# Order of the last-column gain step and the row-norm step in the Vector engine's `transition`, shared by the output projections and the FFNs

A Trainium2 kernel in raw Bass, reviewed for correctness before it was run.

## The reference

~~~python
import math
import jax, jax.numpy as jnp
from jax import lax
import numpy as np
D_MODEL = 2048
BATCH = 1
SEQ = 256
DEPTH = 2
HEAD_DIM = 128
A_WIDTH = D_MODEL // 2
A_GROUPS = A_WIDTH // 128
CHUNK = 128
B_HEADS = (D_MODEL // 2) // HEAD_DIM
B_WIDTH = B_HEADS * HEAD_DIM
DILATED_PAIRS = ((128, 1), (512, 4), (2048, 16))
ATT_BLOCK = 128
C_HEADS = D_MODEL // HEAD_DIM
C_WIDTH = C_HEADS * HEAD_DIM
D_FF = 4 * D_MODEL
N_EVEN = (DEPTH + 1) // 2
N_ODD = DEPTH // 2
RMS_EPS = 1e-6
LN_EPS = 1e-5
kernel_name = "hybrid_gmlp_dilated_stickbreak_trunk"
def rmsnorm(x, g):
    xf = x.astype(jnp.float32)
    y = xf * lax.rsqrt(jnp.mean(xf * xf, axis=-1, keepdims=True) + RMS_EPS)
    return (y * g.astype(jnp.float32)).astype(x.dtype)
def layernorm(x, g, b):
    xf = x.astype(jnp.float32)
    mu = jnp.mean(xf, axis=-1, keepdims=True)
    var = jnp.mean(jnp.square(xf - mu), axis=-1, keepdims=True)
    y = (xf - mu) * lax.rsqrt(var + LN_EPS)
    return (y * g.astype(jnp.float32) + b.astype(jnp.float32)).astype(x.dtype)
def alibi_slopes(n):
    return jnp.exp2(-8.0 * (jnp.arange(n, dtype=jnp.float32) + 1.0) / n)
def spatial_gating_unit(u, v, ln_g, ln_b, w_s, b_s):
    bsz, t, _ = v.shape
    v = layernorm(v, ln_g, ln_b)
    vg = v.reshape(bsz, t // CHUNK, CHUNK, A_GROUPS, A_WIDTH // A_GROUPS)
    w = jnp.tril(w_s).astype(v.dtype)
    mixed = jnp.einsum('gij,bcjgd->bcigd', w, vg) + b_s.T.astype(v.dtype)[None, None, :, :, None]
    return u * mixed.reshape(bsz, t, A_WIDTH)
def dilated_branch(q, k, v, window, dilation, slopes):
    bsz, t, h, dh = q.shape
    blk = ATT_BLOCK
    win_sub = window // dilation
    period = dilation * blk
    tp = -(-t // period) * period
    pad = tp - t
    sub_len = tp // dilation
    nb = sub_len // blk
    def to_sub(a):
        a = jnp.pad(a, ((0, 0), (0, pad), (0, 0), (0, 0)))
        a = a.reshape(bsz, sub_len, dilation, h, dh).transpose(0, 2, 3, 1, 4)
        return a.reshape(bsz, dilation, h, nb, blk, dh)
    qs, ks, vs = to_sub(q), to_sub(k), to_sub(v)
    def with_prev(a):
        prev = jnp.concatenate([jnp.zeros_like(a[:, :, :, :1]), a[:, :, :, :-1]], axis=3)
        return jnp.concatenate([prev, a], axis=4)
    kw, vw = with_prev(ks), with_prev(vs)
    s = jnp.einsum('brhnqe,brhnke->brhnqk', qs, kw).astype(jnp.float32)
    qi = jnp.arange(blk)[:, None]
    kj = jnp.arange(2 * blk)[None, :]
    dist = qi + blk - kj
    band = (dist >= 0) & (dist <= win_sub)
    first = (jnp.arange(nb) == 0)[:, None, None] & (kj < blk)[None]
    valid = band[None] & ~first
    bias = -slopes[:, None, None] * (dist * dilation).astype(jnp.float32)[None]
    s = s + bias[None, None, :, None]
    s = jnp.where(valid[None, None, None], s, -jnp.inf)
    m = jnp.max(s, axis=-1, keepdims=True)
    p = jnp.exp(s - m)
    den = jnp.sum(p, axis=-1, keepdims=True)
    o = jnp.einsum('brhnqk,brhnke->brhnqe', p, vw.astype(jnp.float32)) / den
    lse = (m + jnp.log(den))[..., 0]
    o = o.reshape(bsz, dilation, h, sub_len, dh).transpose(0, 3, 1, 2, 4).reshape(bsz, tp, h, dh)[:, :t]
    lse = lse.reshape(bsz, dilation, h, sub_len).transpose(0, 3, 1, 2).reshape(bsz, tp, h)[:, :t]
    return o, lse
def dilated_mixture(q, k, v):
    slopes = alibi_slopes(q.shape[2])
    outs, lses = [], []
    for window, dilation in DILATED_PAIRS:
        o, lse = dilated_branch(q, k, v, window, dilation, slopes)
        outs.append(o)
        lses.append(lse)
    wts = jax.nn.softmax(jnp.stack(lses, axis=0), axis=0)
    o = jnp.sum(wts[..., None] * jnp.stack(outs, axis=0), axis=0)
    return o.astype(q.dtype)
def gmlp_dilated_layer(h, w_in, ln_g, ln_b, w_s, b_s, w_out):
    bsz, t, _ = h.shape
    z = h @ w_in
    u, va, q, k, vb = jnp.split(z, [A_WIDTH, 2 * A_WIDTH, 2 * A_WIDTH + B_WIDTH, 2 * A_WIDTH + 2 * B_WIDTH], axis=-1)
    a_out = spatial_gating_unit(jax.nn.gelu(u, approximate=False), jax.nn.gelu(va, approximate=False), ln_g, ln_b, w_s, b_s)
    q = q.reshape(bsz, t, B_HEADS, HEAD_DIM) * (HEAD_DIM ** -0.5)
    k = k.reshape(bsz, t, B_HEADS, HEAD_DIM)
    vb = vb.reshape(bsz, t, B_HEADS, HEAD_DIM)
    b_out = dilated_mixture(q, k, vb).reshape(bsz, t, B_WIDTH)
    return jnp.concatenate([a_out, b_out], axis=-1) @ w_out
def stick_breaking_attention(q, k, v):
    bsz, h, t, dh = q.shape
    nb = t // ATT_BLOCK
    qb = q.reshape(bsz, h, nb, ATT_BLOCK, dh).transpose(2, 0, 1, 3, 4)
    kpos = jnp.arange(t)
    def block(args):
        qblk, start = args
        z = jnp.einsum('bhqe,bhke->bhqk', qblk, k).astype(jnp.float32)
        qpos = start + jnp.arange(ATT_BLOCK)
        causal = kpos[None, :] < qpos[:, None]
        log_1m_beta = jnp.where(causal, jax.nn.log_sigmoid(-z), 0.0)
        rev = lax.cumsum(log_1m_beta, axis=3, reverse=True)
        excl = jnp.concatenate([rev[..., 1:], jnp.zeros_like(rev[..., :1])], axis=-1)
        a = jnp.where(causal, jnp.exp(jax.nn.log_sigmoid(z) + excl), 0.0)
        return jnp.einsum('bhqk,bhke->bhqe', a.astype(v.dtype), v)
    o = lax.map(block, (qb, jnp.arange(nb) * ATT_BLOCK))
    return o.transpose(1, 0, 3, 2, 4).reshape(bsz, t, h * dh)
def stick_breaking_layer(h, w_in, w_out):
    bsz, t, _ = h.shape
    q, k, v = jnp.split(h @ w_in, 3, axis=-1)
    def heads(a):
        return a.reshape(bsz, t, C_HEADS, HEAD_DIM).transpose(0, 2, 1, 3)
    o = stick_breaking_attention(heads(q) * (HEAD_DIM ** -0.5), heads(k), heads(v))
    return o @ w_out
def squared_relu_mlp(h, w1, w2):
    return jnp.square(jax.nn.relu(h @ w1)) @ w2
def setup_inputs(seed: int = 0) -> dict:
    key = jax.random.key(seed)
    ks = jax.random.split(key, 16)
    f32 = jnp.float32
    def nrm(k, shape, scale):
        return jax.random.normal(k, shape, f32) * scale
    def gain(k, shape):
        return 1.0 + 0.02 * jax.random.normal(k, shape, f32)
    return {
        "x": jax.random.normal(ks[0], (BATCH, SEQ, D_MODEL), f32),
        "norm_pre_mix": gain(ks[1], (DEPTH, D_MODEL)),
        "norm_post_mix": gain(ks[2], (DEPTH, D_MODEL)),
        "norm_pre_ffn": gain(ks[3], (DEPTH, D_MODEL)),
        "norm_post_ffn": gain(ks[4], (DEPTH, D_MODEL)),
        "ab_w_in": nrm(ks[5], (N_EVEN, D_MODEL, 2 * A_WIDTH + 3 * B_WIDTH), D_MODEL ** -0.5),
        "sgu_ln_g": gain(ks[6], (N_EVEN, A_WIDTH)),
        "sgu_ln_b": nrm(ks[7], (N_EVEN, A_WIDTH), 0.02),
        "sgu_w": nrm(ks[8], (N_EVEN, A_GROUPS, CHUNK, CHUNK), CHUNK ** -0.5),
        "sgu_b": 1.0 + nrm(ks[9], (N_EVEN, A_GROUPS, CHUNK), 0.1),
        "ab_w_out": nrm(ks[10], (N_EVEN, A_WIDTH + B_WIDTH, D_MODEL), (A_WIDTH + B_WIDTH) ** -0.5),
        "sb_w_in": nrm(ks[11], (N_ODD, D_MODEL, 3 * C_WIDTH), D_MODEL ** -0.5),
        "sb_w_out": nrm(ks[12], (N_ODD, C_WIDTH, D_MODEL), C_WIDTH ** -0.5),
        "ffn_w1": nrm(ks[13], (DEPTH, D_MODEL, D_FF), D_MODEL ** -0.5),
        "ffn_w2": nrm(ks[14], (DEPTH, D_FF, D_MODEL), D_FF ** -0.5),
    }
def reference(x, norm_pre_mix, norm_post_mix, norm_pre_ffn, norm_post_ffn,
              ab_w_in, sgu_ln_g, sgu_ln_b, sgu_w, sgu_b, ab_w_out,
              sb_w_in, sb_w_out, ffn_w1, ffn_w2):
    for layer in range(DEPTH):
        h = rmsnorm(x, norm_pre_mix[layer])
        i = layer // 2
        if layer % 2 == 0:
            y = gmlp_dilated_layer(h, ab_w_in[i], sgu_ln_g[i], sgu_ln_b[i], sgu_w[i], sgu_b[i], ab_w_out[i])
        else:
            y = stick_breaking_layer(h, sb_w_in[i], sb_w_out[i])
        x = x + rmsnorm(y, norm_post_mix[layer])
        h = rmsnorm(x, norm_pre_ffn[layer])
        y = squared_relu_mlp(h, ffn_w1[layer], ffn_w2[layer])
        x = x + rmsnorm(y, norm_post_ffn[layer])
    return x
_drawn_inputs = setup_inputs
def setup_inputs(seed=0):
    import zlib
    import numpy as np
    out = dict(_drawn_inputs(seed))
    spreads = {}
    factors = {'norm_post_mix': 2.941,
     'norm_pre_ffn': 3.245,
     'norm_post_ffn': 10.363,
     'sgu_ln_g': 6.931,
     'sgu_ln_b': 7.124}
    for name, (base, spread) in spreads.items():
        noise = np.random.default_rng([zlib.crc32(name.encode()), seed]).standard_normal(out[name].shape)
        drawn = base * np.exp(spread * noise) if base else spread * noise
        out[name] = __import__('jax').numpy.asarray(drawn.astype(out[name].dtype))
    for name, factor in factors.items():
        out[name] = (out[name] * factor).astype(out[name].dtype)
    return out
~~~

## The kernel before

This version passed the check below.

Parts that the change does not touch are left out, as marked.

~~~python
from contextlib import ExitStack
import numpy as np
import concourse.bass as bass
from concourse import mybir
F32 = mybir.dt.float32
F32R = mybir.dt.float32r
ALU = mybir.AluOpType
ACT = mybir.ActivationFunctionType
AX = mybir.AxisListType
P = 128
T = 256
TB = T // P
D = 2048
KT = D // P
NC = 512
TICKS = KT // 2
QUARTERS = 4
RING = 4
A_W = D // 2
GROUPS = A_W // P
LAYERS = 2
POWERS_TO_X = (1, 3, 4, 5)
X_BANK = (6, 7, 4, 5, 2, 3, 6, 7)
DFF = 4 * D
FGROUPS = DFF // D
HG = 4
L0_HEADS = 8
L1_GROUPS = 4
SCALE = float(P) ** -0.5
RMS_EPS = 1e-6
LN_EPS = 1e-5
TRI = 3 * P
FAR = 1e30
ROW_HALVES = [(b, slice(h * D // 2, (h + 1) * D // 2)) for b in range(TB) for h in range(2)]
X_PARTS = 4
U_IN0, U_OUT0, U_FFN0, U_IN1, U_OUT1, U_FFN1, UNITS = 0, 10, 14, 46, 58, 62, 94
OUT_ORDER = ([(u, s) for u in range(3) for s in range(6)] + [(u, s) for u in range(3) for s in (6, 7)]
             + [(3, s) for s in range(8)])
OUT_BUF = [0, 1, 2, 0]
OUT_POST = {20: 0, 22: 1, 24: 2}
GATE, GATE_HI, GATE_LO = (5, 7, 10, 12), (6, 9, 11, 13), (6, 9, 11, 13)
MIX = (1, 2, 8, 9)
TURNS_GATE = {9: 3, 11: 2, 13: 3, 14: 4, 15: 4}
TURNS_L0 = {11: 4, 12: 4, 13: 4, 14: 4}
TURNS_L1 = {9: 2, 10: 2, 11: 4, 12: 2, 13: 4, 14: 2}
TURNS_K = {17: 4, 18: 4, 19: 4, 20: 4}
# ... lines 47 to 58 left out
def trunk_kernel(nc, x_in, pre_mix, post_mix, pre_ffn, post_ffn, ab_w_in, ln_g, ln_b, sgu_w, sgu_b,
                 ab_w_out, sb_w_in, sb_w_out, ffn_w1, ffn_w2, shapes, out):
    ctx = ExitStack()
    with ctx:
        def sb(name, shape, dt=F32):
            return ctx.enter_context(nc.sbuf_tensor(name, shape, dt))
        def sem(name):
            return ctx.enter_context(nc.semaphore(name))
# ... lines 67 to 96 left out
        ps = ctx.enter_context(nc.psum_tensor("ps", [P, 8, 512], F32))
# ... lines 98 to 184 left out
        def _(sp):
# ... lines 186 to 258 left out
            for b, first, end in ((0, 0, 2), (0, 2, 4), (1, 0, 2), (1, 2, 3), (1, 3, 4)):
                sp.wait_ge(s_xupd, 2 * X_PARTS * 3 + X_PARTS * b + end)
                cols = slice(first * D // X_PARTS, end * D // X_PARTS)
                sp.dma_start(out[0, b * P:(b + 1) * P, cols], x_sb[:, b, cols]).then_inc(s_out, 16)
            sp.wait_ge(s_out, 16 * 5)
        @block.gpsimd
        def _(pool):
# ... lines 266 to 285 left out
            for layer in range(LAYERS):
                power(rs_x)
                pool.wait_ge(s_xupd, 2 * X_PARTS * (2 * layer + 1))
                nc.gpsimd.memset(y_sb[:, :, :], 0.0).then_inc(s_y0, 1)
                if layer == 0:
                    power(rs_x)
        @block.scalar
        def _(act):
# ... lines 294 to 330 left out
            def evacuate(k, j):
                act.wait_ge(s_tr, 8 * k + j + 1)
                part = slice(P, T) if k and j < 2 else slice(0, T)
                split_pair(k, j, part).then_inc(s_ehi, 1)
            def fill(k, u):
# ... lines 336 to 351 left out
            def squares_x_half(k, i):
                b, half = ROW_HALVES[i]
                if k:
                    act.wait_ge(s_xupd, 2 * X_PARTS * (k - 1) + 2 * (i + 1))
                else:
                    for semaphore in ((s_x[3],) if i % 2 else s_x[0:3]):
                        act.wait_ge(semaphore, 16)
                junk_free()
# ... lines 360 to 372 left out
            def transition(k, u, source, ready):
                for b in range(TB):
# ... lines 375 to 377 left out
                    if k < 4:
                        if b == 0:
                            conv(u, 0)
                            conv(u, 1)
                            split_block0(k)
                        else:
                            squares_x_half(k, 0)
                            fill(k, u)
# ... lines 386 to 430 left out
            def out_phase(u0, extras, k):
# ... lines 432 to 440 left out
                def ready(b):
                    if b == 0:
                        act.wait_ge(s_block0, k)
                    else:
                        act.wait_ge(pe_ticks, 8 * u0 + 32)
                transition(k, u0 + 4, [ps[:, b, :] for b in range(TB)], ready)
            def ffn(u0, layer):
# ... lines 448 to 454 left out
                                                    scale=rst[:, 6 + b:7 + b])
                    last.then_inc(f_relu, 1)
                    act.wait_ge(f_relu, f + 1)
                    nc.scalar.activation(sq_tok, relu_tok, ACT.Square).then_inc(f_sq, 1)
                def split_hi(g, j):
                    act.wait_ge(f_turned, f0 + 4 * g + (j + 1))
                    for i in range(0, 4, 2):
                        nc.scalar.activation(hid_hi[:, 4 * j + i:4 * j + i + 2, :], sq_T[:, i:i + 2, :], ACT.Copy
                                             ).then_inc(f_hi, 1)
                def group_up(g):
                    for j in range(4):
                        unit(u0 + 8 * g + j, lambda: squares_of(g, j), {3: [lambda: split_hi(g, j - 1)]} if j else None)
                def group_down(g):
                    unit(u0 + 8 * g + 4, nothing, {3: [lambda: split_hi(g, 3)]})
                    with act.Fori(1, 4) as j:
                        unit(u0 + 8 * g + 4 + j, nothing)
                act.wait_ge(s_pow, POWERS_TO_X[2 * layer + 1])
                group_up(0)
                group_down(0)
                with act.Fori(1, FGROUPS - 1) as g:
                    group_up(g)
                    group_down(g)
                group_up(FGROUPS - 1)
                total = [junk[:, b * NC:(b + 1) * NC] for b in range(TB)]
                u = u0 + 8 * (FGROUPS - 1) + 4
                def ready(b, j=3):
                    act.wait_ge(s_ysum, 8 * layer + 2 * j + b + 1)
                for j in range(3):
                    def post(j=j):
                        for b in range(TB):
                            ready(b, j)
                            square_y(total[b], j, b)
                    unit(u + j, post, {3: [lambda: split_hi(FGROUPS - 1, 3)]} if j == 0 else None)
                for t in range(1, 4):
                    conv_at(u + 3, t)
                transition(2 * layer + 2, u + 4, total, ready)
            def load_gain_rows(i, g, l, signal):
                act.dma_start(tmp[i * KT:(i + 1) * KT, HG - 1, 0:P], g[l].rearrange("(k p) -> k p", p=P)
                              ).then_inc(signal, 16)
            load_gain_rows(0, pre_mix, 0, s_row0)
            act.wait_ge(s_half, 1)
            nc.scalar.activation(warm[:, :], neg_half[:, :], ACT.Gelu)
            for i, (g, l) in enumerate(((pre_ffn, 0), (pre_mix, 1), (pre_ffn, 1))):
                load_gain_rows(i + 1, g, l, s_rows)
            act.wait_ge(s_prepT, 1)
            nc.scalar.activation(gpre[:, 0:KT], ps[:, 0, 0:KT], ACT.Copy).then_inc(s_prep, 1)
            for i, (landed, done) in enumerate(((s_w0, s_w0hi), (s_w1, hi_ready))):
                act.wait_ge(landed, 16)
                nc.scalar.activation(w_hi[:, 0, i, :], w_raw[:, 0, i, :], ACT.Copy).then_inc(done, 1)
            act.wait_ge(s_prep, 1)
            act.wait_ge(s_ehi, 1)
            fill(0, 0)
            def gelu_v(j):
                unit_finished(j)
                act.wait_ge(s_pow, 1)
                for b in range(TB):
                    last = nc.scalar.activation(va_n[:, b, j * NC:(j + 1) * NC], ps[:, 2 * j + b, :], ACT.Gelu,
                                                scale=rst[:, 6 + b:7 + b])
                last.then_inc(act_post, 1)
            def gelu_u(j):
                unit_finished(2 + j)
                for b in range(TB):
                    last = nc.scalar.activation((q_flat, k_flat)[j][:, b, :], ps[:, 2 * j + b, :], ACT.Gelu,
                                                scale=rst[:, 6 + b:7 + b])
                last.then_inc(act_post, 1)
            def gate_hi(m):
                act.wait_ge(s_gate, m + 1)
                nc.scalar.activation(hid_hi[:, 2 * m:2 * m + 2, :],
                                     gated[m % 2], ACT.Copy).then_inc(s_ghi, 1)
            def small_parts():
                act.wait_ge(s_prepT, 2)
                nc.scalar.activation(gpre[:, KT:4 * KT], ps[:, 5, KT:4 * KT], ACT.Copy).then_inc(s_prep, 1)
                act.wait_ge(s_prepT, 4)
                act.wait_ge(s_ssx, 4)
                nc.scalar.activation(sgu_wT, ps[:, 6:8, :].rearrange("p b (g i) -> p (b g) i", i=P), ACT.Copy
                                     ).then_inc(s_prep, 1)
            unit(0, lambda: gelu_v(0), first=4)
            unit(1, lambda: gelu_v(1), {6: [small_parts]})
            for j in range(2):
                unit(2 + j, lambda j=j: gelu_u(j))
            qkv_group(4, {t: [lambda m=m: gate_hi(m)] for m, t in enumerate(GATE_HI)})
            qkv_group(7, l0_extras(0))
            out_phase(U_OUT0, l0_extras(1), 1)
            ffn(U_FFN0, 0)
            def suffix_matrices():
                act.wait_ge(s_cst, 16)
                nc.scalar.activation(sum_mats[:, :], cst[:, P:3 * P], ACT.Copy).then_inc(s_sums, 1)
            qkv_group(U_IN1, {9: [suffix_matrices]})
            for g in range(1, L1_GROUPS):
                qkv_group(U_IN1 + 3 * g, l1_extras(g - 1))
            out_phase(U_OUT1, l1_extras(L1_GROUPS - 1), 3)
            ffn(U_FFN1, 1)
        @block.vector
        def _(dve):
            steps, powers = [0], [0]
            def chain(ins):
                steps[0] += 1
                ins.then_inc(s_dve, 1)
                dve.wait_ge(s_dve, steps[0])
            def conv(u, t):
                dve.wait_ge(hi_ready, 8 * u + (t + 1))
                h = 2 * (t % 2)
                nc.vector.tensor_tensor(w_lo[:, t % RING, :, :], w_raw[:, t // 2, h:h + 2, :],
                                        w_hi[:, t % RING, :, :].bitcast(F32), ALU.subtract).then_inc(lo_ready, 1)
            def conv_at(u, t):
                if t < 4:
                    conv(u, t + 4)
                elif not (isinstance(u, int) and u == UNITS - 1):
                    conv(u + 1, t - 4)
            def unit(u, post, extras=None, first=1):
                for t in range(first, TICKS):
                    for f in (extras or {}).get(t, []):
                        f()
                    conv_at(u, t)
                post()
                for f in (extras or {}).get(TICKS, []):
                    f()
                if not (isinstance(u, int) and u == UNITS - 1):
                    conv(u + 1, 4)
            def unit_finished(u):
                dve.wait_ge(pe_ticks, 8 * u + 8)
            def rsqrt(dst, src, scale, eps):
                nc.vector.tensor_scalar(dst, src, scale, eps, ALU.mult, ALU.add).then_inc(s_mean, 1)
                powers[0] += 1
                dve.wait_ge(s_pow, powers[0])
            def raise_power(ins):
                ins.then_inc(s_mean, 1)
                powers[0] += 1
                return powers[0]
            def update_x(k, b, parts):
                dve.wait_ge(s_yl, 2 * k - 1 + b)
                for i in parts:
                    cols = slice(i * D // X_PARTS, (i + 1) * D // X_PARTS)
                    nc.vector.scalar_tensor_tensor(x_sb[:, b, cols], y_sb[:, b, cols], rst[:, 2 + b:3 + b],
                                                   x_sb[:, b, cols], ALU.mult, ALU.add).then_inc(s_xupd, 1)
            def evacuate(k, j):
                dve.wait_ge(s_ehi, 8 * k + j + 1)
                for i in range(2):
                    kt = 2 * j + i
                    last = nc.vector.scalar_tensor_tensor(
                        act_lo[:, kt, :], ps[:, X_BANK[j], i * T:(i + 1) * T], gpre[:, k * KT + kt:k * KT + kt + 1],
                        act_hi[:, kt, :].bitcast(F32), ALU.mult, ALU.subtract)
                last.then_inc(s_elo, 1)
            def fill(k, u):
                for j in range(8):
                    if k == 0 and j > 1 or k and (1 if k == 2 else 2) <= j < 5:
                        conv(u, j)
                    if k == 0 or j >= 1:
                        evacuate(k, j)
                    if k == 0 and j == 1:
                        conv(u, j)
                    if k and j == 5:
                        mean_x(k)
            def mean_x(k):
                dve.wait_ge(s_ssx, 4 * (k + 1))
                chain(nc.vector.tensor_reduce(rst[:, 4:6], ssx[:, :, :], AX.X, ALU.add))
                return raise_power(nc.vector.tensor_scalar(rst[:, 6:8], rst[:, 4:6], 1.0 / D, RMS_EPS,
                                                           ALU.mult, ALU.add))
            def turn(dst, src, squares):
                for n in squares:
                    tp, fq = n // 4, n % 4
                    rows = src[32 * tp:32 * tp + 32, :, :].rearrange("p b (h q f) -> p b h q f", h=4, q=4)
                    cols = dst[32 * fq:32 * fq + 32, :, :].rearrange("p h (b q t) -> p b h q t", b=TB, q=4)
                    last = nc.vector.transpose(cols[:, :, :, tp, :], rows[:, :, :, fq, :])
                return last
            def turns(plan, dst, src):
                at, extras = 0, {}
                for t, n in plan.items():
                    extras[t] = [lambda a=at, n=n: turn(dst, src, range(a, a + n))]
                    at += n
                return extras
            def merged(*plans):
                every = {}
                for plan in plans:
                    for t, f in plan.items():
                        every[t] = every.get(t, []) + f
                return every
            def transition(k, u, take):
                dve.wait_ge(s_ssy, 8 * (k - 1) + 6)
                chain(nc.vector.tensor_reduce(rst[:, 0:2], ssy[:, :, 0:3], AX.X, ALU.add))
                nc.vector.tensor_scalar(rst[:, 0:2], rst[:, 0:2], 0.25 / D, RMS_EPS / 4, ALU.mult, ALU.add).then_inc(s_part, 1)
                dve.wait_ge(s_part, k)
                def rsqrt_y(b):
                    quarter, half, r = rst[:, 12 + b:13 + b], rst[:, 10 + b:11 + b], rst[:, 2 + b:3 + b]
                    dve.wait_ge(s_ssy, 8 * (k - 1) + 7 + b)
                    nc.vector.tensor_scalar(quarter, ssy[:, b, 3:4], 0.25 / D, rst[:, b:b + 1], ALU.mult, ALU.add)
                    dve.wait_ge(s_root, 2 * (k - 1) + b + 1)
                    chain(nc.vector.reciprocal(r, half))
                    chain(nc.vector.scalar_tensor_tensor(half, quarter, r, half, ALU.mult, ALU.add))
                    chain(nc.vector.reciprocal(r, half))
                take(0, 0)
                rsqrt_y(0)
                take(0, 1)
                held = X_PARTS if k in (1, 3) else X_PARTS - 1
                update_x(k, 0, range(held))
                if k in (1, 3):
                    conv(u, 0)
                take(1, 0)
                update_x(k, 0, range(held, X_PARTS))
                rsqrt_y(1)
                take(1, 1)
                dve.sem_inc(post_done, 1)
                if k == 4:
                    update_x(k, 1, range(X_PARTS))
                    return
                first = 2 if k == 2 else 3
                update_x(k, 1, range(first))
                if k == 2:
                    conv(u, 0)
                    evacuate(k, 0)
                else:
                    evacuate(k, 0)
                    conv(u, 1)
                update_x(k, 1, range(first, X_PARTS))
                fill(k, u)
            def l0_scores(h, head):
                dve.wait_ge(s_sc, head + 1)
                dve.wait_ge(s_cst, 16)
                nc.vector.scalar_tensor_tensor(zs[:, h, :], far_c, -(2.0 ** -(head + 1)), ps[:, 4 + h, 0:TRI],
                                               ALU.mult, ALU.add).then_inc(s_zs, 1)
            def halves(t):
                return t[:, :, 0:P], t[:, :, P:TRI]
            def l0_max(grp):
                dve.wait_ge(s_zs, 4 * grp + 4)
                for i, z in enumerate(halves(zs)):
                    nc.vector.tensor_reduce(mx[:, i, :], z, AX.X, ALU.max).then_inc(s_sm, 1)
            def l0_less_max(grp):
                dve.wait_ge(s_sm, 4 * grp + 2)
                for i, z in enumerate(halves(zs)):
                    m = mx[:, i, :].unsqueeze(2).broadcast_to([P, HG, z.shape[2]])
                    nc.vector.tensor_tensor(z, z, m, ALU.subtract).then_inc(s_sm, 1)
            def l0_count(grp):
                dve.wait_ge(s_ex, grp + 1)
                chain(nc.vector.tensor_tensor(zs[:, :, :], zs[:, :, :],
                                              count_c.unsqueeze(1).broadcast_to([P, HG, TRI]), ALU.mult))
            def l0_normalise(grp):
                for i, z in enumerate(halves(zs)):
                    chain(nc.vector.tensor_reduce(den[:, i, :], z, AX.X, ALU.add))
                chain(nc.vector.reciprocal(rden[:, :, :], den[:, :, :]))
                for i, z in enumerate(halves(zs)):
                    m = rden[:, i, :].unsqueeze(2).broadcast_to([P, HG, z.shape[2]])
                    nc.vector.tensor_tensor(z, z, m, ALU.mult).then_inc(s_pn, 1)
            def o_lo(n, b, tile):
                dve.wait_ge(s_ohi, n + 1)
                nc.vector.tensor_tensor(hid_lo[:, bass.ds(tile, 2), :], ps[:, 6 + b, :].rearrange("p (h t) -> p h t", t=T),
                                        hid_hi[:, bass.ds(tile, 2), :].bitcast(F32), ALU.subtract).then_inc(s_olo, 1)
            def l0_extras(grp):
                return {1: [lambda: l0_max(grp)], 2: [lambda: l0_less_max(grp)], 4: [lambda: l0_count(grp)],
                        5: [lambda: l0_normalise(grp)],
                        10: [lambda: o_lo(2 * grp, 0, 8 + 4 * grp), lambda: o_lo(2 * grp + 1, 1, 8 + 4 * grp + 2)]}
            def l1_scores(h, grp):
                dve.wait_ge(s_sc, 4 * grp + (L0_HEADS + h + 1))
                nc.vector.tensor_tensor(zs[:, h, :], ps[:, 4 + h, 0:TRI], mask_c, ALU.add).then_inc(s_zs, 1)
            def l1_softplus(b, grp):
                dve.wait_ge(s_ab, 6 * grp + 3 * b + 3)
                t = tmp[:, 2 * b:2 * b + 2, :]
                nc.vector.scalar_tensor_tensor(t, zs[:, 2 * b:2 * b + 2, :], 0.0, t, ALU.max, ALU.add).then_inc(s_sp, 1)
            def l1_exponent(b, grp):
                dve.wait_ge(s_S, 2 * grp + (b + 1))
                for z, sums in ((zs[:, 2 * b:2 * b + 2, 0:T], ps[:, 6, :]), (zs[:, 2 * b:2 * b + 2, T:TRI], ps[:, 7, 0:T])):
                    last = nc.vector.tensor_tensor(z, z, sums.rearrange("p (h t) -> p h t", h=2), ALU.add)
                last.then_inc(s_e, 1)
            def l1_soft_lo(b, grp):
                dve.wait_ge(s_sphi, 2 * grp + (b + 1))
                nc.vector.tensor_tensor(soft_lo[:, :, :], tmp[:, 2 * b:2 * b + 2, :], soft_hi[:, :, :].bitcast(F32), ALU.subtract
                                        ).then_inc(s_splo, 1)
            def l1_extras(grp):
                return {3: [lambda: l1_softplus(0, grp)], 6: [lambda: l1_softplus(1, grp), lambda: l1_soft_lo(0, grp)],
                        9: [lambda: l1_exponent(0, grp)], 10: [lambda: l1_soft_lo(1, grp)],
                        12: [lambda: l1_exponent(1, grp)],
                        15: [lambda: o_lo(2 * grp + 4, 0, 4 * grp), lambda: o_lo(2 * grp + 5, 1, 4 * grp + 2)]}
            def qkv_group(u, extras, q_plan, scores):
                def scaled(i, dst, factor=None):
                    unit_finished(u + i)
                    for b in range(TB):
                        last = nc.vector.tensor_scalar(dst[:, b, :], ps[:, 2 * ((u + i) % 2) + b, :], rst[:, 6 + b:7 + b], factor,
                                                       ALU.mult, *(() if factor is None else (ALU.mult,)))
                    last.then_inc(post_done, 1)
                    if i < 2:
                        dve.wait_ge(post_done, u + (i + 1))
                k_turns = turns(TURNS_K, kT, k_tok)
                k_turns[20] = [lambda: turn(kT, k_tok, range(12, 16)).then_inc(s_turned, 1)]
                extras = merged(extras, turns(q_plan, qT, q_tok), k_turns,
                                {24: [lambda h=h: scores(h) for h in range(HG)]})
                for i, post in enumerate((lambda: scaled(0, q_tok, SCALE), lambda: scaled(1, k_tok),
                                          lambda: scaled(2, v_sb))):
                    unit(u + i, post, {t - 8 * i: f for t, f in extras.items() if 8 * i < t <= 8 * i + 8})
            def out_phase(u0, extras, k):
                def post(c, t):
                    dve.wait_ge(pe_ticks, 8 * u0 + t)
                    dve.wait_ge(s_gp, 16 * k)
                    cols = slice(c * NC, (c + 1) * NC)
                    for b in (1, 0):
                        if b == 0:
                            dve.wait_ge(s_ssy, 8 * (k - 1) + 2 * c + 1)
                        ins = nc.vector.tensor_tensor(y_sb[:, b, cols], ps[:, 2 * OUT_BUF[c] + b, :], gpost[:, cols],
                                                      ALU.mult)
                        ins.then_inc(s_yg, 1)
                    dve.wait_ge(s_ssy, 8 * (k - 1) + 2 * c + 2)
                    dve.wait_ge(s_yg, 6 * (k // 2) + 2 * c + 2)
                    dve.sem_inc(post_done, 1)
                for t in range(1, 28):
                    for f in extras.get(t, []):
                        f()
                    if t in OUT_POST:
                        post(OUT_POST[t], t)
                    conv_at(u0 + t // 8, t % 8)
                def take(b, step):
                    if step:
                        cols = slice(3 * NC, 4 * NC)
                        nc.vector.tensor_tensor(y_sb[:, b, cols], ps[:, b, :], gpost[:, cols], ALU.mult
                                                ).then_inc(s_yl, 1)
                        dve.wait_ge(s_yl, 2 * k - 1 + b)
                transition(k, u0 + 4, take)
            def ffn(u0, layer):
                f0 = 16 * layer
                def turn_squares(g, j):
                    dve.wait_ge(f_sq, f0 + 4 * g + (j + 1))
                    turn(sq_T, sq_tok, range(0, 6))
                def turned(g, j):
                    def split_lo():
                        for i, done in ((0, f_half), (2, post_done)):
                            dve.wait_ge(f_hi, 2 * f0 + 8 * g + (2 * j + i // 2 + 1))
                            tiles = slice(4 * j + i, 4 * j + i + 2)
                            nc.vector.tensor_tensor(hid_lo[:, tiles, :], sq_T[:, i:i + 2, :],
                                                    hid_hi[:, tiles, :].bitcast(F32), ALU.subtract).then_inc(done, 1)
                    return {1: [lambda: turn(sq_T, sq_tok, range(6, 11))],
                            2: [lambda: turn(sq_T, sq_tok, range(11, 16)).then_inc(f_turned, 1)], 3: [split_lo]}
                def group_up(g):
                    for j in range(4):
                        unit(u0 + 8 * g + j, lambda: turn_squares(g, j), turned(g, j - 1) if j else None)
                def add_y(g, j):
                    u = u0 + 8 * g + 4 + j
                    unit_finished(u)
                    dve.wait_ge(post_done, u)
                    ys = y_sb[:, :, j * NC:(j + 1) * NC]
                    nc.vector.tensor_tensor(ys, ys, bank2(j % 2), ALU.add).then_inc(post_done, 1)
                def group_down(g):
                    for j in range(4):
                        unit(u0 + 8 * g + 4 + j, lambda: add_y(g, j), turned(g, 3) if j == 0 else None)
                group_up(0)
                dve.wait_ge(s_y0, layer + 1)
                group_down(0)
                with dve.Fori(1, FGROUPS - 1) as g:
                    group_up(g)
                    group_down(g)
                group_up(FGROUPS - 1)
                u3 = u0 + 8 * (FGROUPS - 1) + 4
                k = 2 * layer + 2
                total = [junk[:, b * NC:(b + 1) * NC] for b in range(TB)]
                def complete(j, b):
                    if j:
                        dve.wait_ge(s_ssy, 8 * (k - 1) + 2 * (j - 1) + b + 1)
                    nc.vector.tensor_tensor(total[b], y_sb[:, b, j * NC:(j + 1) * NC], ps[:, 2 * (j % 2) + b, :],
                                            ALU.add).then_inc(s_ysum, 1)
                    dve.wait_ge(s_ysum, 8 * layer + 2 * j + b + 1)
                def gained(j, b):
                    dve.wait_ge(s_gp, 16 * k)
                    cols = slice(j * NC, (j + 1) * NC)
                    return nc.vector.tensor_tensor(y_sb[:, b, cols], total[b], gpost[:, cols], ALU.mult)
                for j in range(3):
                    def post(j=j):
                        unit_finished(u3 + j)
                        dve.wait_ge(post_done, u3 + j)
                        for b in range(TB):
                            complete(j, b)
                        gained(j, 0)
                        gained(j, 1).then_inc(post_done, 1)
                    unit(u3 + j, post, turned(FGROUPS - 1, 3) if j == 0 else None)
                for t in range(1, 4):
                    conv_at(u3 + 3, t)
                def take(b, step):
                    if step == 0:
                        if b == 0:
                            dve.wait_ge(s_block0, k)
                            dve.wait_ge(post_done, u3 + 3)
                        else:
                            unit_finished(u3 + 3)
                        complete(3, b)
                    else:
                        gained(3, b).then_inc(s_yl, 1)
                        dve.wait_ge(s_yl, 2 * k - 1 + b)
                transition(k, u3 + 4, take)
            dve.wait_ge(s_prep, 1)
            dve.wait_ge(s_tr, 1)
            for i in range(2):
                last = nc.vector.tensor_scalar(act_hi[:, i, :], ps[:, X_BANK[0], i * T:(i + 1) * T], gpre[:, i:i + 1], None,
                                               ALU.mult)
            last.then_inc(s_ehi, 1)
            for i, (converted, done) in enumerate(((s_w0hi, s_w0lo), (hi_ready, lo_ready))):
                dve.wait_ge(converted, 1)
# ... lines 846 to 848 left out
            def stats_v(j):
# ... lines 850 to 852 left out
                last.then_inc(post_done, 1)
            def layernorm_v(step):
                if step == 0:
                    dve.wait_ge(post_done, 2)
                    for b in range(TB):
                        chain(nc.vector.bn_aggr(bna[:, b, :], bn[:, b, :, :]))
                    rsqrt(rst[:, 8:10], bna[:, :, 1], 1.0, LN_EPS)
                    for b in range(TB):
                        nc.vector.tensor_scalar(va_n[:, b, :], va_n[:, b, :], bna[:, b, 0:1], rst[:, 8 + b:9 + b],
                                                ALU.subtract, ALU.mult).then_inc(s_ln, 1)
                else:
                    dve.wait_ge(s_ln, step + 1)
                    dve.wait_ge(s_sgub, 32)
                    g = (lng_b if step == 1 else lnb_b).unsqueeze(1).broadcast_to([P, TB, A_W])
                    nc.vector.tensor_tensor(va_n, va_n, g, ALU.mult if step == 1 else ALU.add).then_inc(s_ln, 1)
            def turn_u(j):
                dve.wait_ge(act_post, 3 + j)
# ... lines 870 to 908 left out
        def _(pe):
# ... lines 910 to 921 left out
            def closing_ticks(buf, u, k):
                for b in range(TB):
                    for s in range(4, TICKS):
                        if b == 0:
                            pe.wait_ge(lo_ready, 8 * u + s + 1)
                        if b == 1 and s == 7 and k < 4:
                            pe.wait_ge(s_xupd, 2 * X_PARTS * (k - 1) + 1)
                            for j in range(2):
                                last = transpose_pair(j, 0)
# ... lines 931 to 992 left out
            def unit(u, buf, hi=act_hi, lo=act_lo, fresh=None, extras=None, before=None, closing=None):
                need = u if fresh is not None else u - 1
                if not (isinstance(need, int) and need <= 0):
                    pe.wait_ge(post_done, need)
                if fresh == 0:
                    first_ticks()
                elif fresh is not None:
                    opening_ticks(fresh, u, buf)
                for s in range(0 if fresh is None else 2, TICKS):
                    for f in (extras or {}).get(s, []):
                        f()
# ... lines 1004 to 1019 left out
            def transposes(k, u):
                def updated(b, j):
                    pe.wait_ge(s_xupd, 2 * X_PARTS * (k - 1) + X_PARTS * b + j // 2 + 1)
                def keep_busy(bank, n):
                    for _ in range(n):
# ... lines 1025 to 1036 left out
                for j in (2, 3):
                    updated(0, j)
                    transpose_pair(j, 0)
                keep_busy(1, 3 if k == 2 else 0)
                pe.wait_ge(post_done, u)
                for j in (4, 5):
                    updated(0, j)
                    transpose_pair(j, 0)
                keep_busy(1, 2 if k == 2 else 1)
                for j in range(4):
                    if j % 2 == 0:
# ... lines 1048 to 1054 left out
            def late_transposes(k, s):
                if k == 0:
                    pairs = (0, 1) if s == 0 else (s + 1,) if s < 7 else ()
                    if s in (1, 3):
                        pe.wait_ge(s_x[(s + 3) // 2], 16)
                else:
                    pairs = {1: (4, 5, 6), 2: (7,)}.get(s, ())
                    if s == 1:
                        pe.wait_ge(s_xupd, 2 * X_PARTS * k)
                for j in pairs:
                    if k == 0 and j < 2:
# ... lines 1066 to 1071 left out
            def l0_scores(grp):
                pe.wait_ge(s_turned, grp + 1)
                if grp == 0:
                    pe.wait_ge(s_sgt, 4)
                else:
                    pe.wait_ge(s_olo, 2)
                for h in range(HG):
# ... lines 1079 to 1127 left out
            def qkv_group(u, extras, fresh=None):
                for i in range(3):
                    unit(u + i, (u + i) % 2, fresh=fresh if i == 0 else None,
                         extras={t - 8 * i: f for t, f in extras.items() if 8 * i <= t < 8 * i + 8})
            def out_phase(u0, extras, ready, third_free):
                for t, (u, s) in enumerate(OUT_ORDER):
# ... lines 1134 to 1142 left out
                    if t == 28:
                        closing_ticks(OUT_BUF[u], u0 + 3, 1 if u0 == U_OUT0 else 3)
                        break
                    tick_tokens(OUT_BUF[u], s, t % RING, hid_hi, hid_lo, 8 * u0 + t + 1)
            def ffn(u0, k):
# ... lines 1148 to 1150 left out
                def down(g, last=False):
# ... lines 1152 to 1158 left out
                    for j in range(4):
                        unit(u0 + 8 * g + 4 + j, j % 2, hid_hi, hid_lo, before=squares_ready,
                             closing=k + 1 if last and j == 3 else None)
                unit(u0, 0, fresh=k)
                up(0, 1)
# ... lines 1164 to 1217 left out
_INS = ['x', 'norm_pre_mix', 'norm_post_mix', 'norm_pre_ffn', 'norm_post_ffn', 'ab_w_in', 'sgu_ln_g', 'sgu_ln_b',
        'sgu_w', 'sgu_b', 'ab_w_out', 'sb_w_in', 'sb_w_out', 'ffn_w1', 'ffn_w2']
_OUT = ((1, T, D), 'float32')
def kernel(**inputs):
# ... lines 1222 to 1230 left out
    for name, a in arrays.items():
        args.append(nc.dram_tensor(name, a.shape, _mybir.dt.from_np(a.dtype), kind="ExternalInput").ap())
    args.append(nc.dram_tensor("out_dram", _OUT[0], _mybir.dt.from_np(_np.dtype(_OUT[1])), kind="ExternalOutput").ap())
# ... lines 1234 to 1237 left out
~~~

## The change

`transition` closes each sublayer. It finishes the last 512 columns of y for each token block, forms 1/rms of y, and adds the normalised result into `x_sb`. The change runs both steps of `take` together for a block, then the root, then all four parts of `update_x`. This removes the `held` split and makes the two blocks follow one pattern. Gaining the last columns early lets that work proceed while ScalarE is still computing the sum of squares and the root.

~~~diff
--- before.py
+++ after.py
@@ -641,19 +641,17 @@
                     dve.wait_ge(s_root, 2 * (k - 1) + b + 1)
                     chain(nc.vector.reciprocal(r, half))
                     chain(nc.vector.scalar_tensor_tensor(half, quarter, r, half, ALU.mult, ALU.add))
                     chain(nc.vector.reciprocal(r, half))
-                take(0, 0)
+                for step in range(2):
+                    take(0, step)
                 rsqrt_y(0)
-                take(0, 1)
-                held = X_PARTS if k in (1, 3) else X_PARTS - 1
-                update_x(k, 0, range(held))
+                update_x(k, 0, range(X_PARTS))
                 if k in (1, 3):
                     conv(u, 0)
-                take(1, 0)
-                update_x(k, 0, range(held, X_PARTS))
+                for step in range(2):
+                    take(1, step)
                 rsqrt_y(1)
-                take(1, 1)
                 dve.sem_inc(post_done, 1)
                 if k == 4:
                     update_x(k, 1, range(X_PARTS))
                     return
~~~

## The check

The check is the build for the chip, then a run in the instruction-level simulator with its race detector on. The run must end, and the outputs must be finite and agree with the reference within bounds. The ways it can end:

A. it passes
B. a data race: two accesses to the same memory (SBUF, PSUM or DRAM) that nothing orders, a PSUM bank conflict among them
C. a semaphore race: a wait that different increments can meet, or an increment or clear that is not ordered with a wait and can change what the wait sees
D. deadlock or hang: instructions wait on each other for ever, whether the build finds the cycle, the simulator stops, or the run times out
E. NaN or inf turns up in an output or on the way
F. wrong values: finite, but they differ from the reference by more than the check allows
G. a read of memory that was never written or still holds another tile's data, or an access out of bounds
H. the build refuses the kernel: no space, an operand or instruction that the hardware rules do not allow, or a check of the builder such as low-precision accumulation
I. the chip stops the program with an error

## The review, before the run

`transition` has two callers with different `take` functions, so each has to be traced separately.

**FFN (k = 2, 4).**
- Step 0 for block 0 waits `s_block0` and `post_done`. Step 0 for block 1 calls `unit_finished(u3 + 3)`. Both come before `complete(3, b)` reads PSUM.
- `complete` also waits for `s_ssy` at 8(k-1)+5+b, so `total[b]` is free, and then waits on its own `s_ysum`.
- Step 1, `gained(3, b)`, reads only `total[b]` and `gpost` in SBUF. Running it beside ScalarE's square of `total[b]` is read against read in SBUF. It is safe without `rsqrt_y` in front.

**Output projection (k = 1, 3): the place that deserves the least trust.**
- Here `take` does nothing at step 0. Step 1 is `nc.vector.tensor_tensor(y_sb[:, b, cols], ps[:, b, :], gpost[:, cols], ALU.mult` and has no wait in front of it.
- The writer of `ps[:, 0, :]` and `ps[:, 1, :]` is TensorE. `OUT_BUF[3]` is 0, so unit 3 accumulates in banks 0 and 1, and `closing_ticks` writes them last (ticks 28–31, block 0 then block 1).
- Before the change, `rsqrt_y(b)` stood between. Its `dve.wait_ge(s_ssy, 8 * (k - 1) + 7 + b)` is met by ScalarE's square of the same bank. ScalarE takes that square after `ready(b)`, that is `s_block0 >= k` or `pe_ticks >= 8 * u0 + 32`. This one wait ordered the read after TensorE's writes and after ScalarE's read.
- After the change, both steps of `take` precede `rsqrt_y(b)`.

**What VectorE knows at `take(0, 1)` for k = 1.**
- `pe_ticks >= 8*u0 + 24` comes from `OUT_POST`'s last entry.
- `hi_ready` for tick index 31 implies roughly 28 finished ticks, because the ring has four slots.
- `s_ssy >= 6` was already met in `post(2)`.
- `s_part` is VectorE's own increment.
- None of these covers ticks 28–31 of block 0. The last of those ticks needs `lo_ready` 8*(u0+3)+8, which VectorE signals in the `conv_at` just before `transition`.
- Only a small reduce and a `tensor_scalar` separate that signal from the PSUM read, so TensorE is probably still accumulating in bank 0.

**The same fault for block 1.** At `take(1, 1)`, the intervening `conv(u, 0)` waits `hi_ready` 8u+1. That says at most that a ring slot came free, not that tick 32 is done. ScalarE's square of the same bank is also unordered with VectorE's read. The Trainium skill's PSUM page says different engines on one bank and quadrant collide, two reads included. Even if timing were kind, no semaphore joins the accesses, and a race detector needs only that.

**Other checks.**
- `s_yl`: one increment per block, waits of 2k-1+b, so 1,2 / 3,4 / 5,6 / 7,8. Unchanged.
- `s_xupd`: still eight per transition, block 0 before block 1. TensorE's wait for 8(k-1)+1 in `closing_ticks` is met by `update_x(k, 0, ...)` before VectorE waits for block 1, so there is no cycle.
- `s_root`, `s_part` and the `s_dve` chain keep their counts. `rst` columns are used in the same order.
- `post_done` is still raised after both reads of the last banks.
- Dropping `held` only moves the fourth part of `update_x` earlier. `y_sb` for block 0 is complete by then, through the `s_yl` wait.
- Shapes, dtypes and operand placement are unchanged, so the build has nothing new to refuse.
- Banks 0 and 1 were written earlier, so a premature read gives finite partial sums rather than NaN. Without a race check the symptom would be wrong values in the last 512 columns of y.

Chances: A 3%, B 90%, C 1%, D 1%, E 0.5%, F 3%, G 1%, H 0.3%, I 0.2%.

Forecast: B.

## The result

The version failed with a data race.

~~~text
PsumBankConflict: PSUM bank conflict (core 0): DVE READ(ps) and the earlier PE WRITE(ps) both use PSUM bank 0, partitions 0-31, and nothing orders them: the earlier instruction is PE instruction #1439 and engine DVE is only synchronized with PE instructions through #1415. Two engines may not access one 2048-byte PSUM bank within the same 32-partition quadrant at the same time, reads included and whether or not their bytes overlap (here partitions 0-127 on PE and 0-127 on DVE): the bank is one single-ported RAM per partition and the hardware does not arbitrate. On trn2 the NEFF runs to completion and NRT reports TRAINIUM_NC_ERROR_TYPE_PSUM_COLLISION (NRT_EXEC_COMPLETED_WITH_ERR, code 1004), a colliding read can return corrupted data and a colliding Activation or DVE write is mostly dropped; measured for every pairing of a PE write, an Activation read or write and a DVE read or write in one block, clean across quadrants and across banks. Order the two with a semaphore wait, or put them on different banks. (neuron-cc's scheduler fences such pairs, in a pass concourse does not run; Tile serializes the accesses to each PSUM bank.)
Prior Instruction I-8388 :  PE Matmult out=[dt.float32@ps_set:[[4096, 128], [1, 512]]] in=[dt.float32r@w_hi_set+3584:[[4096, 128], [1, 512]], dt.float32r@hid_lo_set+3840:[[4096, 128], [1, 128]]] start_tensor_calc=False stop_tensor_calc=True tile_size=(128, 128) tile_position=(0, 0)  update:S[s_block0]++1
Current Instruction I-4177 : DVE TensorTensor wait:S[s_part]>=1 out=[dt.float32@y_sb_set+1536:[[4096, 128], [1, 512]]] in=[dt.float32@ps_set:[[4096, 128], [1, 512]], dt.float32@gpost_set+1536:[[2048, 128], [1, 512]]] op=AluOpType.mult  update:S[s_yl]++1
~~~

## Why

**The fault.** In `transition`, the change runs both steps of `take` for a block before that block's `rsqrt_y`:

`for step in range(2):` / `take(0, step)` / `rsqrt_y(0)`

For an output projection, `take` in `out_phase` does nothing at step 0. At step 1 it multiplies `ps[:, b, :]` by `gpost[:, cols]` and has no wait before the read. Its ordering came from its caller. In the earlier version `rsqrt_y(0)` ran first and executed `dve.wait_ge(s_ssy, 8 * (k - 1) + 7 + b)`.

**The order that was lost, for k = 1.**
- The message shows that PE instruction #1439, the earlier write, carries `update:S[s_block0]++1`.
- ScalarE's `ready(0)` is `act.wait_ge(s_block0, k)`. ScalarE's `transition` is given `ps[:, b, :]` as its `source`; the lines that square it and raise `s_ssy` are left out.
- VectorE's wait for `s_ssy` at 7 followed from that work, so it ordered the read after TensorE's write and after ScalarE's use of the bank.

**What is left.** The current instruction is a multiply that reads `ps_set` at offset 0 and writes `y_sb_set+1536`. That is block 0, columns 1536 to 2047, which is `take(0, 1)`. It shows `wait:S[s_part]>=1`, which is `dve.wait_ge(s_part, k)` with k = 1. VectorE itself raises `s_part`, so this wait says nothing about TensorE.

VectorE's other knowledge is older. `post(2)` waits for `pe_ticks` 8*10 + 24 = 104. The last conversion before `transition` is at t = 27, `conv_at(u0 + 3, 3)`, that is `conv(u0 + 3, 7)`. It waits for `hi_ready` of tick 31, whose ring slot was last used by tick 27. If ScalarE refills a slot only after TensorE has left it, 28 ticks are known to be finished.

Unit 3 still has four ticks of block 0 to run, in `closing_ticks` (`range(4, TICKS)`). The message gives a gap of 1439 - 1415 = 24 instructions. That fits four ticks of six matmuls each, but the tick code is left out, so this is an inference.

Bank 0 is therefore still TensorE's when VectorE may read it. The checker stops at that read and names the write that raises `s_block0`.

**Block 1.** The second loop makes the same exchange for bank 1. Between the loops stand `rsqrt_y(0)`, `update_x` and `conv(u, 0)`, and none of them waits for the last tick of block 1. Before that tick TensorE even waits for `s_xupd` at 8*(k-1) + 1, a count that VectorE first reaches in `update_x(k, 0, ...)`. The run stopped before this place.

**Repair.** None is shown. The smallest is to put `rsqrt_y(b)` back between `take(b, 0)` and `take(b, 1)` for both blocks (not run). This should cure the fault, because the wait inside `rsqrt_y` then stands before the read again, as in the version that passed. An equal repair waits for `s_ssy` at 8*(k-1) + 7 + b inside `out_phase`'s `take`, before the read (not run). Waiting on `s_block0` alone would order block 0 against TensorE but leave ScalarE's access to the same bank unordered.

**What has no part in it.** Replacing `held` with `range(X_PARTS)` only moves part of `update_x`, which touches SBUF. The FFN's `take` keeps its own PSUM waits at step 0, and its step 1 reads `total[b]` from SBUF.

**Not settled.** No run shows whether the block 1 pair or the ScalarE pair would be reported next, or whether the version without `held` passes once the order is restored.

## On a chip

Yes, it can do harm on the chip: by the Trainium skill's PSUM page, the hardware does not arbitrate two engines on one bank and quadrant, so an overlap ends in `PSUM_COLLISION` (status 1004) and can return corrupted data to the read. By the code, a premature read could also pick up partial sums of block 0 for the last 512 columns of y. How often the two overlap on a chip is not shown.

## The review in hindsight

The review was right in both letter and place. The deciding step was to trace `transition` once per caller and see that `out_phase`'s `take` "has no wait in front of it", so that its ordering came from `rsqrt_y`'s wait on `s_ssy`. It then listed what VectorE already knew at `take(0, 1)` for k = 1 and stopped at "roughly 28 finished ticks".

The message agrees with it on the engines and the bank. The wait it shows is on `s_part`, which the review had set aside as VectorE's own increment, and its gap of 24 instructions fits the four ticks, 28 to 31, that the review found uncovered. It also kept the FFN path apart, where the step moved ahead of `rsqrt_y` reads only SBUF.

## What to carry to other kernels

When a change moves a step that reads PSUM past another step, look for the wait that ordered the read: it may sit inside the step that was jumped over. If a shared routine takes a callback, trace every caller, because one callback may bring its own waits and another may rely on the routine's. List the last tick of the producing engine that each earlier wait proves, and compare it with the last write to the bank. Count other readers of that bank too, since two engines reading one bank and quadrant at the same time also collide.
